# A change to a kernel

A Trainium2 kernel in Tile for eight cores. Each change is traced through the code before it is run; then its result is given, and at the end why.

## The reference

~~~python
import jax, jax.numpy as jnp
from jax import lax
import numpy as np
D_MODEL = 1024
BATCH = 1
SEQ = 2048
DEPTH = 1
MEM_LEN = 256
N_MIXERS = 2
CHUNK = 64
NORM_EPS = 1e-6
GLA_HEADS = 4
GLA_DK = (D_MODEL // 2) // GLA_HEADS
GLA_DV = D_MODEL // GLA_HEADS
GLA_GATE_RANK = 16
GLA_TAU = 16.0
HGRN_EXPAND = 128
HGRN_HEADS = D_MODEL // HGRN_EXPAND
HGRN_DF = HGRN_EXPAND
HGRN_FDIM = HGRN_HEADS * HGRN_DF
HGRN_DI = D_MODEL // HGRN_HEADS
XA_HEADS = 4
XA_DH = 128
XA_DIM = XA_HEADS * XA_DH
MLP_HIDDEN = 4 * D_MODEL
MIX_OUT_DIM = D_MODEL + XA_DIM
GLA_SPLITS = (GLA_HEADS * GLA_DK, GLA_HEADS * GLA_DK, GLA_HEADS * GLA_DV, GLA_GATE_RANK, D_MODEL, XA_DIM)
HGRN_SPLITS = (HGRN_FDIM, HGRN_FDIM, D_MODEL, D_MODEL, XA_DIM)
GLA_IN_DIM = sum(GLA_SPLITS)
HGRN_IN_DIM = sum(HGRN_SPLITS)
kernel_name = "hybrid_gla_hgrn2_memxattn_sqrelu"
def rms_norm(x, gain):
    x32 = x.astype(jnp.float32)
    y = x32 * lax.rsqrt(jnp.mean(x32 * x32, axis=-1, keepdims=True) + NORM_EPS)
    return (y * gain.astype(jnp.float32)).astype(x.dtype)
def split_cols(a, sizes):
    idx = [int(v) for v in np.cumsum(sizes)[:-1]]
    return jnp.split(a, idx, axis=-1)
def chunked_gated_linear_attention(q, k, v, log_decay):
    B, T, H, dk = q.shape
    dv = v.shape[-1]
    n = T // CHUNK
    def to_chunks(a):
        return a.astype(jnp.float32).reshape(B, n, CHUNK, H, a.shape[-1]).transpose(1, 0, 3, 2, 4)
    causal = jnp.tril(jnp.ones((CHUNK, CHUNK), dtype=bool))[None, None, :, :, None]
    def step(S, inp):
        qb, kb, vb, gb = inp
        b = jnp.cumsum(gb, axis=2)
        rel = jnp.exp(jnp.where(causal, b[:, :, :, None, :] - b[:, :, None, :, :], -jnp.inf))
        attn = jnp.einsum('bhtd,bhsd,bhtsd->bhts', qb, kb, rel)
        o = (jnp.einsum('bhtd,bhdv->bhtv', qb * jnp.exp(b), S)
             + jnp.einsum('bhts,bhsv->bhtv', attn, vb))
        b_last = b[:, :, -1, :]
        S = (jnp.exp(b_last)[..., None] * S
             + jnp.einsum('bhsd,bhsv->bhdv', kb * jnp.exp(b_last[:, :, None, :] - b), vb))
        return S, o
    S0 = jnp.zeros((B, H, dk, dv), jnp.float32)
    _, o = lax.scan(step, S0, (to_chunks(q), to_chunks(k), to_chunks(v), to_chunks(log_decay)))
    return o.transpose(1, 0, 3, 2, 4).reshape(B, T, H, dv)
def gla_branch(h, w_in, w_gate2, b_gate, out_gain):
    B, T, _ = h.shape
    q, k, v, g_lr, r, xq = split_cols(h @ w_in, GLA_SPLITS)
    q = q.reshape(B, T, GLA_HEADS, GLA_DK) * (GLA_DK ** -0.5)
    k = k.reshape(B, T, GLA_HEADS, GLA_DK)
    v = v.reshape(B, T, GLA_HEADS, GLA_DV)
    z = (g_lr @ w_gate2 + b_gate).astype(jnp.float32)
    log_alpha = (jax.nn.log_sigmoid(z) / GLA_TAU).reshape(B, T, GLA_HEADS, GLA_DK)
    o = chunked_gated_linear_attention(q, k, v, log_alpha)
    o = rms_norm(o, out_gain) * jax.nn.silu(r.astype(jnp.float32)).reshape(B, T, GLA_HEADS, GLA_DV)
    return o.reshape(B, T, D_MODEL).astype(h.dtype), xq
def hgrn2_branch(h, w_in, lower_bound, out_gain):
    B, T, _ = h.shape
    q, f, i, g, xq = split_cols(h @ w_in, HGRN_SPLITS)
    q = jax.nn.silu(q).reshape(B, T, HGRN_HEADS, HGRN_DF) * (HGRN_DF ** -0.5)
    lb = lower_bound.astype(jnp.float32)
    forget = lb + (1.0 - lb) * jax.nn.sigmoid(f.astype(jnp.float32))
    k = (1.0 - forget).reshape(B, T, HGRN_HEADS, HGRN_DF)
    log_f = jnp.log(forget).reshape(B, T, HGRN_HEADS, HGRN_DF)
    i = i.reshape(B, T, HGRN_HEADS, HGRN_DI)
    o = chunked_gated_linear_attention(q, k, i, log_f)
    o = rms_norm(o, out_gain) * jax.nn.silu(g.astype(jnp.float32)).reshape(B, T, HGRN_HEADS, HGRN_DI)
    return o.reshape(B, T, D_MODEL).astype(h.dtype), xq
def memory_cross_attention(xq, m, w_kv):
    B, T, _ = xq.shape
    km, vm = split_cols(m @ w_kv, (XA_DIM, XA_DIM))
    qh = xq.reshape(B, T, XA_HEADS, XA_DH)
    km = km.reshape(B, -1, XA_HEADS, XA_DH)
    vm = vm.reshape(B, -1, XA_HEADS, XA_DH)
    scores = jnp.einsum('bthd,bmhd->bhtm', qh, km).astype(jnp.float32) * (XA_DH ** -0.5)
    p = jax.nn.softmax(scores, axis=-1).astype(vm.dtype)
    out = jnp.einsum('bhtm,bmhd->bthd', p, vm)
    return out.reshape(B, T, XA_DIM)
def sq_relu_mlp(h, w_up, w_down):
    u = jax.nn.relu(h @ w_up)
    return (u * u) @ w_down
def setup_float32(seed: int = 0) -> dict:
    key = jax.random.key(0)
    ks = jax.random.split(key, 20)
    n_gla = len(range(0, DEPTH, N_MIXERS))
    n_hgrn = len(range(1, DEPTH, N_MIXERS))
    f32 = jnp.float32
    def w(k, shape, fan_in):
        return jax.random.normal(k, shape, f32) * (fan_in ** -0.5)
    def gain(k, shape):
        return 1.0 + 0.02 * jax.random.normal(k, shape, f32)
    return {
        "x": jax.random.normal(ks[0], (BATCH, SEQ, D_MODEL), f32),
        "mem": jax.random.normal(ks[1], (BATCH, MEM_LEN, D_MODEL), f32),
        "norm_mix": gain(ks[2], (DEPTH, D_MODEL)),
        "norm_mem": gain(ks[3], (DEPTH, D_MODEL)),
        "w_kv": w(ks[4], (DEPTH, D_MODEL, 2 * XA_DIM), D_MODEL),
        "w_out": w(ks[5], (DEPTH, MIX_OUT_DIM, D_MODEL), MIX_OUT_DIM),
        "norm_mlp": gain(ks[6], (DEPTH, D_MODEL)),
        "w_up": w(ks[7], (DEPTH, D_MODEL, MLP_HIDDEN), D_MODEL),
        "w_down": w(ks[8], (DEPTH, MLP_HIDDEN, D_MODEL), MLP_HIDDEN),
        "gla_w_in": w(ks[9], (n_gla, D_MODEL, GLA_IN_DIM), D_MODEL),
        "gla_w_gate2": w(ks[10], (n_gla, GLA_GATE_RANK, GLA_HEADS * GLA_DK), GLA_GATE_RANK),
        "gla_b_gate": 0.1 * jax.random.normal(ks[11], (n_gla, GLA_HEADS * GLA_DK), f32),
        "gla_out_gain": gain(ks[12], (n_gla, GLA_DV)),
        "hgrn_w_in": w(ks[13], (n_hgrn, D_MODEL, HGRN_IN_DIM), D_MODEL),
        "hgrn_lower_bounds": 0.1 * jax.random.normal(ks[14], (DEPTH, HGRN_FDIM), f32),
        "hgrn_out_gain": gain(ks[15], (n_hgrn, HGRN_DI)),
        "final_norm": gain(ks[16], (D_MODEL,)),
    }
def reference_float32(x, mem, norm_mix, norm_mem, w_kv, w_out, norm_mlp, w_up, w_down,
              gla_w_in, gla_w_gate2, gla_b_gate, gla_out_gain,
              hgrn_w_in, hgrn_lower_bounds, hgrn_out_gain, final_norm):
    p = jax.nn.softmax(hgrn_lower_bounds.astype(jnp.float32), axis=0)
    lower_bounds = jnp.cumsum(p, axis=0) - p[0]
    for i in range(DEPTH):
        j = i // N_MIXERS
        h = rms_norm(x, norm_mix[i])
        m = rms_norm(mem, norm_mem[i])
        if i % N_MIXERS == 0:
            y_mix, xq = gla_branch(h, gla_w_in[j], gla_w_gate2[j], gla_b_gate[j], gla_out_gain[j])
        else:
            y_mix, xq = hgrn2_branch(h, hgrn_w_in[j], lower_bounds[i], hgrn_out_gain[j])
        y_mem = memory_cross_attention(xq, m, w_kv[i])
        x = x + jnp.concatenate([y_mix, y_mem.astype(y_mix.dtype)], axis=-1) @ w_out[i]
        x = x + sq_relu_mlp(rms_norm(x, norm_mlp[i]), w_up[i], w_down[i])
    return rms_norm(x, final_norm)
_drawn_inputs = setup_float32
def setup_float32(seed=0):
    import zlib
    import numpy as np
    out = dict(_drawn_inputs(seed))
    spreads = {}
    factors = {'norm_mix': 2.81,
     'norm_mem': 8.0,
     'norm_mlp': 9.997,
     'gla_out_gain': 18.874,
     'final_norm': 8.103}
    for name, (base, spread) in spreads.items():
        noise = np.random.default_rng([zlib.crc32(name.encode()), seed]).standard_normal(out[name].shape)
        drawn = base * np.exp(spread * noise) if base else spread * noise
        out[name] = __import__('jax').numpy.asarray(drawn.astype(out[name].dtype))
    for name, factor in factors.items():
        out[name] = (out[name] * factor).astype(out[name].dtype)
    return out
def setup_inputs():
    return {k: jnp.asarray(v).astype(jnp.bfloat16) for k, v in setup_float32(0).items()}
def reference(**inputs):
    out = reference_float32(**{k: v.astype(jnp.float32) for k, v in inputs.items()})
    return jax.tree.map(lambda v: v.astype(jnp.bfloat16), out)
~~~

## The kernel

This version passes the check below. Parts that the changes do not touch are left out, as marked.

~~~python
from contextlib import ExitStack
import numpy as np
import concourse.bass as bass
import concourse.tile as tile
from concourse import mybir
from concourse.libnrt import PhysicalAddress
from concourse.replica_groups import get_dma_mask_from_physical, logical_to_physical_core_id
BF = mybir.dt.bfloat16
F32 = mybir.dt.float32
ALU = mybir.AluOpType
ACTF = mybir.ActivationFunctionType
AX = mybir.AxisListType
ENG = mybir.EngineType
P = 128
D = 1024
KT = D // P
TOK = 256
NT = TOK // P
H = 4
DV = 256
EPS = 1e-6
ITAU = 1.0 / 16.0
QS = float(P) ** -0.5
LIM = 1100.0
GROUPS = [list(range(8))]
EIGHT = ("core_a", "core_b", "hbm")
def input_shard_spec():
    return {
        "x": (None, EIGHT, None),
        "mem": (None, EIGHT, None),
        "w_kv": (None, None, EIGHT),
    }
def kernel(tc: tile.TileContext, ins: dict, outs: list) -> None:
    nc = tc.nc
    V, S, G, T = nc.vector, nc.scalar, nc.gpsimd, nc.tensor
# ... lines 36 to 44 left out
    with ExitStack() as es:
# ... lines 46 to 54 left out
        def b2(shape, dt=BF):
            return tr.tile(shape, dt, name="b2")
        def f4(shape, dt):
            return gl.tile(shape, dt, name="f4", bufs=4)
        def bank(dt=F32):
            return ps.tile([P, 512 if dt == F32 else 1024], dt, name="bank")
        loads = []
        gates = []
        flag = cst.tile([1, 2], F32, name="flag")
        def load(dst, src, ahead=2):
            i = nc.sync.dma_start(out=dst, in_=src)
            while gates:
                tc.add_manual_dep(
# ... lines 68 to 71 left out
            if len(loads) >= ahead:
                tc.add_manual_dep(
# ... lines 74 to 79 left out
        xn = cst.tile([P, NT, D], BF, name="xn")
        xv = ins["x"][0].rearrange("(t p) d -> p t d", p=P)
        for c in range(2):
            nc.sync.dma_start(out=xn[:, :, c * 512 : c * 512 + 512], in_=xv[:, :, c * 512 : c * 512 + 512])
        rows = cst.tile([32, P], BF, name="rows")
        S.dma_start(out=rows[0:8, :], in_=ins["norm_mix"][0].rearrange("(k p) -> k p", p=P))
        S.preload_act_table_set("natural_log_exp_and_others")
        wg2 = cst.tile([P, 512], BF, name="wg2")
        w_g = cst.tile([P, KT, 32], BF, name="w_g")
        zero = cst.tile([P, P], BF, name="zero")
# ... lines 90 to 93 left out
        def win(c0):
            w = wp.tile([P, KT, 512], BF, name="w")
            load(w[:], w_in[:, :, c0 : c0 + 512])
            return w
        w_k = wp.tile([P, KT, 512], BF, name="w")
        for c in range(4):
            load(w_k[:, 2 * c : 2 * c + 2, :], w_in[:, 2 * c : 2 * c + 2, 512:1024], 4)
            if c == 1:
                memn = gl.tile([32, D], BF, name="memn")
                load(memn[:], ins["mem"][0], 4)
            if c == 2:
                with nc.allow_non_contiguous_dma("narrow gate projection"):
                    load(w_g[:, :, 0:16], w_in[:, :, 2048:2064], 4)
        w_v = [wp.tile([P, KT, 512], BF, name="w") for _ in range(2)]
# ... lines 108 to 111 left out
        wkv = gl.tile([P, KT, P], BF, name="wkv")
# ... lines 113 to 115 left out
        def wrow(src, c):
            w = wp.tile([P, 4, D], BF, name="w")
            load(w[:], src[:, 4 * c : 4 * c + 4, :])
            return w
        def gate_next(on):
            gates.append(on)
        ones = cst.tile([P, TOK], F32, name="ones")
        V.memset(ones[:], 1.0)
        epst = cst.tile([P, 1], F32, name="epst")
        V.memset(epst[:], EPS)
        onesb = cst.tile([P, P], BF, name="onesb")
        V.memset(onesb[:], 1.0)
        glr = cst.tile([P, TOK], BF, name="glr")
        onet = cst.tile([P, 1], F32, name="onet")
        V.memset(onet[:], 1.0)
        mhalf = cst.tile([P, H], F32, name="mhalf")
        V.memset(mhalf[:], -0.5)
        eyes = cst.tile([P, 2 * P], BF, name="eyes")
        ident, mask = eyes[:, 0:P], eyes[:, P : 2 * P]
        G.memset(eyes[:], 1.0)
        G.affine_select(ident, ident, [[1, P]], ALU.is_equal, 0.0, base=0, channel_multiplier=-1)
        brow = cst.tile([P, 2], F32, name="brow")
        G.tensor_copy(brow[:, 0:1], ident[:, 16:17])
        G.tensor_scalar(brow[:, 1:2], brow[:, 0:1], -1.0, 1.0, ALU.mult, ALU.add)
        G.affine_select(mask, mask, [[1, P]], ALU.is_ge, 0.0, base=0, channel_multiplier=-1)
        for q in range(4):
            G.dma_start(out=wg2[q * 32 : q * 32 + 16, :], in_=ins["gla_w_gate2"][0])
        at = gl.tile([P, H * NT, P], BF, name="at")
        G.memset(at[64:128, :, 0:64], 0.0)
        sout = gl.tile([P, 8, P], BF, name="sout")
        G.memset(sout[:, 0, :], 0.0)
        sst = gl.tile([P, 8, 132], BF, name="sst")
        G.memset(sst[:, :, 128:132], 0.0)
        def warm(n):
            pw = bank()
            for _ in range(n):
                T.matmul(pw[:, 0:P], zero[:], zero[:], start=True, stop=True)
        warm(22)
        def rstd_act(ms, nm, bias=None):
            ln = sm.tile(list(ms.shape), F32, name="ln_" + nm)
            S.activation(ln[:], ms, ACTF.Ln, bias=(bias or epst)[:])
            r = sm.tile(list(ms.shape), F32, name="rs_" + nm)
            S.activation(r[:], ln[:], ACTF.Exp, scale=-0.5)
            return r
        def transpose8(dst, src):
            for k in range(KT):
                T.transpose(dst[:, k * P : (k + 1) * P], src[:, k * P : (k + 1) * P], ident)
        def gained(dst, pt, gain, k0):
            V.tensor_tensor(
                dst, pt[:, 0 : 4 * P].rearrange("p (k t) -> p k t", k=4),
                gain[:, k0 : k0 + 4].unsqueeze(2).to_broadcast([P, 4, P]), ALU.mult,
            )
        hT = gl.tile([P, KT, TOK], BF, name="hT")
        msx = cst.tile([P, NT], F32, name="msx")
        ptx = [bank(BF) for _ in range(4)]
        def x_transpose(i):
            for t in range(NT):
                for k in range(2):
                    T.transpose(
                        ptx[i][:, (t * 2 + k) * P : (t * 2 + k + 1) * P],
                        xn[:, t, (2 * i + k) * P : (2 * i + k + 1) * P], ident,
                    )
        def x_gained(i):
            V.tensor_tensor(
                hT[:, 2 * i : 2 * i + 2, :].rearrange("p k (t f) -> p t k f", t=NT),
                ptx[i][:, 0:512].rearrange("p (t k f) -> p t k f", t=NT, k=2),
                g_mix[:, 2 * i : 2 * i + 2].unsqueeze(1).unsqueeze(3).to_broadcast([P, NT, 2, P]), ALU.mult,
            )
        rows2 = cst.tile([32, P], BF, name="rows2")
# ... lines 185 to 189 left out
        grow = cst.tile([P, DV], BF, name="grow")
        isv = cst.tile([P, 2], F32, name="isv")
        pid = G.partition_id()
        G.dma_start(out=isv[:], in_=half_d[bass.ds(pid * P, P), :])
        msp = cst.tile([P, 2, NT], F32, name="msp")
        def x_square(c, t):
            junk = b2([P, D])
            S.activation(
                junk[:, 0:512], xn[:, t, c * 512 : c * 512 + 512], ACTF.Square, scale=1.0 / 32.0,
                accum_out=msp[:, c, t : t + 1],
            )
        ptr = bank(BF)
        T.transpose(ptr[:, 0:8], rows[0:8, :], ident[0:8, 0:8])
        g_mix = cst.tile([P, 8], F32, name="g_mix")
# ... lines 204 to 213 left out
        def k_quarter(kq):
            for c in range(H):
                for k in (2 * kq, 2 * kq + 1):
                    T.matmul(
                        pks[c][:, 0:TOK], w_k[:, k, c * P : (c + 1) * P], hT[:, k, :],
                        start=k == 0, stop=k == KT - 1,
                    )
# ... lines 221 to 224 left out
        ln = sm.tile([P, NT], F32, name="ln_x")
        S.activation(ln[:], msx[:], ACTF.Ln, bias=epst[:])
        rsx = cst.tile([P, NT], F32, name="rsx")
        S.activation(rsx[:], ln[:], ACTF.Exp, scale=-0.5)
        msm = cst.tile([32, 1], F32, name="msm")
        junk = b2([P, D])
        S.activation(junk[0:32, :], memn[:], ACTF.Square, scale=1.0 / 32.0, accum_out=msm[:])
        lnm = sm.tile([32, 1], F32, name="ln_m")
        S.activation(lnm[:], msm[:], ACTF.Ln, bias=epst[0:32, :])
        rsm = sm.tile([32, 1], F32, name="rs_m")
        S.activation(rsm[:], lnm[:], ACTF.Exp, scale=-0.5)
        rhb = sm.tile([P, NT], BF, name="rhb")
        rlo = sm.tile([P, NT], F32, name="rlo")
# ... lines 238 to 244 left out
        hrs = cst.tile([P, NT], F32, name="hrs")
        G.tensor_scalar(hrs[:], rsx[:], 0.5, None, ALU.mult)
        ihr2 = cst.tile([P, NT], F32, name="ihr2")
        G.tensor_scalar(ihr2[:], msx[:], EPS, 4.0, ALU.add, ALU.mult)
        fold = {}
        for w, dt in ((64, BF), (32, BF), (32, F32)):
            m = cst.tile([P, P], dt, name="fold%d%s" % (w, "f" if dt == F32 else "b"))
# ... lines 252 to 269 left out
        rsG = cst.tile([P, TOK], F32, name="rsG")
        S.activation(rsG[:], pr[:, 0:TOK], ACTF.Identity, scale=brow[:, 1:2], bias=brow[:, 0:1])
        rsB = cst.tile([P, TOK], F32, name="rsB")
# ... lines 273 to 275 left out
        V.tensor_scalar(mn[0:32, :], memn[:], rsm[:], None, ALU.mult)
        def proj_T(w, dst, c2, scale, between=None, out=True):
            pb = bank()
            for c in range(2):
# ... lines 280 to 285 left out
                if c == 0 and between is not None:
                    between()
            o = dst[:, c2 * 2 : c2 * 2 + 2, :]
            pv = pb[:].rearrange("p (c t) -> p c t", c=2)
            rb = rsB[:].unsqueeze(1).to_broadcast([P, 2, TOK])
            def put(c=None):
                sl = slice(0, 2) if c is None else slice(c, c + 1)
                V.scalar_tensor_tensor(o[:, sl], pv[:, sl], scale, rb[:, sl], ALU.mult, ALU.mult)
            if not out:
                return put
            put()
        kT = gl.tile([P, H, TOK], BF, name="kT")
        absz = f4([P, H, TOK], F32)
        bc = gl.tile([P, H, TOK], F32, name="bc")
# ... lines 300 to 320 left out
        gcol = cst.tile([P, 18], F32, name="gcol")
# ... lines 322 to 326 left out
        mTs = gl.tile([P, KT, 32], BF, name="mTs")
# ... lines 328 to 331 left out
        mT = f4([P, 8, 256], BF)
        with tc.collective(replica_groups=GROUPS, shared_outs=[mT[:]], sems=1) as cc:
            cc.remote_dma_broadcast_einops(
                mT[:], mTs[:].rearrange("p k t -> p (k t)"), remote_sem=cc.sems[0],
                repeat="R p f -> S p R f",
            )
            cc.wait_inc(cc.sems[0], 16, acquire=[mT[:]])
        bes = cst.tile([P, H], F32, name="bes")
        kh = b2([P, H, TOK])
# ... lines 341 to 354 left out
        def kh_mult(h2, e):
            sl = slice(h2 * 2, h2 * 2 + 2)
            V.tensor_tensor(kh[:, sl, :], kT[:, sl, :], e[:], ALU.mult)
        vt = gl.tile([P, NT, D], BF, name="vt")
        def v_out(n, t, pb, eng):
            o = vt[:, t, n * 512 : (n + 1) * 512]
            if eng is S:
                S.activation(o, pb[:], ACTF.Identity, scale=rsx[:, t : t + 1])
            else:
                for c in range(2):
                    V.tensor_scalar(
                        o[:, c * DV : (c + 1) * DV], pb[:, c * DV : (c + 1) * DV],
                        rsx[:, t : t + 1], None, ALU.mult,
                    )
        def v_mm(n, t, pb, ks):
            for k in ks:
                T.matmul(
                    pb[:], hT[:, k, t * P : (t + 1) * P], w_v[n][:, k, :],
                    start=k == 0, stop=k == KT - 1,
                )
# ... lines 375 to 382 left out
        khn = gl.tile([P, H * NT, P], BF, name="khn")
        def kh_transpose(h2):
            pt = bank(BF)
            for i in range(4):
                h = h2 * 2 + i // NT
                T.transpose(pt[:, i * P : (i + 1) * P], kh[:, h, (i % NT) * P : (i % NT + 1) * P], ident)
            V.tensor_copy(khn[:, h2 * 4 : h2 * 4 + 4, :].rearrange("p i d -> p (i d)"), pt[:, 0:512])
        def state_local(h2, eng):
# ... lines 391 to 399 left out
            if eng is V:
                V.tensor_copy(o, i)
            else:
                S.copy(o, i)
        def decays(n, m, ref):
            w = f4([P, n, m], F32)
            b = bc[:].rearrange("p h t -> p (h t)").rearrange("p (n m) -> p n m", n=n)
            G.tensor_tensor(w[:], b, b[:, :, ref : ref + 1].to_broadcast([P, n, m]), ALU.subtract)
            return w
        def exp_to(dst, src, sign):
            S.activation(dst, src, ACTF.Exp, scale=sign * ITAU)
        qT = gl.tile([P, H, TOK], BF, name="qT")
        kh_mult(0, gate_e[0])
# ... lines 413 to 427 left out
        kvm = gl.tile([P, TOK], BF, name="kvm")
# ... lines 429 to 434 left out
        kvr = gl.tile([P, 2, TOK], BF, name="kvr")
# ... lines 436 to 445 left out
        w_r = [wp.tile([P, KT, 512], BF, name="w")]
        load(w_r[0][:, 0:4, :], w_in[:, 0:4, 2064:2576])
        rcv = gl.tile([P, 8, 132], BF, name="rcv")
        kva = gl.tile([P, 8, TOK], BF, name="kva")
        with tc.collective(replica_groups=GROUPS, shared_outs=[rcv[:], kva[:]], sems=2) as cc:
            cc.remote_dma_broadcast_einops(
                rcv[:], sst[:], remote_sem=cc.sems[0], rearrange="R P S F -> S P R F"
            )
            cc.remote_dma_broadcast_einops(
                kva[:], kvm[:], remote_sem=cc.sems[1], repeat="R p f -> S p R f"
            )
            sent = G.memset(flag[:, 0:1], 0.0)
            cc.wait_inc(cc.sems[0], 16, acquire=[rcv[:]])
            cc.wait_inc(cc.sems[1], 16, acquire=[kva[:]])
        gate_next(sent)
        load(w_r[0][:, 4:8, :], w_in[:, 4:8, 2064:2576])
        w_r.append(win(2576))
        nc.sync.dma_start(out=grow[:], in_=ins["gla_out_gain"][0].partition_broadcast(P))
        V.tensor_scalar(wd[:], wd[:], LIM, -LIM, ALU.min, ALU.max)
        e1, e2 = b2([P, 16, 64]), b2([P, 16, 64])
# ... lines 466 to 469 left out
        qd = gl.tile([P, 16, 64], BF, name="qd")
        kd = gl.tile([P, 16, 64], BF, name="kd")
        qb = gl.tile([P, 8, 64], BF, name="qb")
        kb = gl.tile([P, 8, 64], BF, name="kb")
# ... lines 474 to 480 left out
        aj = cst.tile([P, 8], F32, name="aj")
        V.tensor_tensor(aj[:], rcv[:, :, 128], rcv[:, :, 129], ALU.add)
        S.activation(aj[:], aj[:], ACTF.Exp, scale=ITAU)
        acc = gl.tile([P, 8, P], F32, name="acc")
        G.tensor_copy(sout[:, 1, :], rcv[:, 0, 0:P])
        for r in range(1, 7):
            V.scalar_tensor_tensor(
                acc[:, r + 1, :], rcv[:, 0, 0:P] if r == 1 else acc[:, r, :], aj[:, r : r + 1],
                rcv[:, r, 0:P], ALU.mult, ALU.add,
            )
# ... lines 491 to 494 left out
        sin = gl.tile([P, 8, P], BF, name="sin")
        with tc.collective(replica_groups=GROUPS, shared_outs=[sin[:]], sems=1) as cc:
            cc.remote_dma_broadcast_einops(
                sin[:], sout[:], remote_sem=cc.sems[0], rearrange="R P S F -> S P R F"
            )
            sent = G.memset(flag[:, 1:2], 0.0)
            cc.wait_inc(cc.sems[0], 16, acquire=[sin[:]])
        sinv = sin[:].rearrange("p s d -> p (s d)").rearrange("p (h v) -> p h v", h=H)
        gate_next(sent)
# ... lines 504 to 510 left out
        qa = gl.tile([P, H, P], BF, name="qa")
        ka = gl.tile([P, H, P], BF, name="ka")
        qi = gl.tile([P, H, TOK], BF, name="qi")
# ... lines 514 to 518 left out
        sg = gl.tile([P, NT, D], BF, name="sg")
# ... lines 520 to 528 left out
            def put():
                o = sg[:, t, n * 512 : (n + 1) * 512]
                V.scalar_tensor_tensor(o, th[:], 1.0, pb[:], ALU.add, ALU.mult)
# ... lines 532 to 534 left out
        def gate_gain(n, t, eng):
            o = sg[:, t, n * 512 : (n + 1) * 512].rearrange("p (h v) -> p h v", h=2)
            eng.tensor_tensor(o, o, grow[:].unsqueeze(1).to_broadcast([P, 2, DV]), ALU.mult)
# ... lines 538 to 542 left out
        r00 = proj_r(0, 0, False)
        at01 = gl.tile([P, H, P], BF, name="at01")
        def intra():
            for g in range(2):
                pb = bank()
                eng = V
                for ii in range(4):
                    i = g * 4 + ii
                    o = ii * P
                    T.matmul(pb[0:64, o : o + 64], kd[:, 2 * i, :], qd[:, 2 * i, :], start=True, stop=True)
                    T.matmul(pb[0:64, o + 64 : o + 128], kb[:, i, :], qb[:, i, :], start=True, stop=True)
                    T.matmul(pb[64:128, o + 64 : o + 128], kd[:, 2 * i + 1, :], qd[:, 2 * i + 1, :], start=True, stop=True)
                pv = pb[:].rearrange("p (i t) -> p i t", i=4)
                eng.tensor_tensor(
                    at[0:64, g * 4 : g * 4 + 4, :], pv[0:64],
                    mask[0:64, :].unsqueeze(1).to_broadcast([64, 4, P]), ALU.mult,
                )
                eng.tensor_tensor(
                    at[64:128, g * 4 : g * 4 + 4, 64:128], pv[64:128, :, 64:128],
                    mask[64:128, 64:128].unsqueeze(1).to_broadcast([64, 4, 64]), ALU.mult,
                )
            pb = bank()
            for h in range(H):
                T.matmul(pb[:, h * P : (h + 1) * P], ka[:, h, :], qa[:, h, :], start=True, stop=True)
            S.copy(at01[:].rearrange("p h t -> p (h t)"), pb[:])
        yT = gl.tile([P, 12, TOK], BF, name="yT")
        def o_mm(t, before_last=None):
            pos = [bank(), bank()]
            ss = sm.tile([P, H], F32, name="ss_o")
            for h in range(H):
                if h == H - 1 and before_last is not None:
                    before_last()
                o = pos[h // 2][:, (h % 2) * DV : (h % 2 + 1) * DV]
                vs = [vt[:, tt, h * DV : (h + 1) * DV] for tt in range(NT)]
                T.matmul(o, at[:, h * NT + t, :], vs[t], start=True, stop=False)
                if t == 1:
                    T.matmul(o, at01[:, h, :], vs[0], start=False, stop=False)
                T.matmul(o, qi[:, h, t * P : (t + 1) * P], sinv[:, h, :], start=False, stop=True)
            for h in range(H):
                o = pos[h // 2][:, (h % 2) * DV : (h % 2 + 1) * DV]
                junk = b2([P, DV])
                S.activation(junk[:], o, ACTF.Square, scale=1.0 / 16.0, accum_out=ss[:, h : h + 1])
            return pos, ss
        def o_norm(t, pos, ss):
            ro = sm.tile([P, H], F32, name="ro")
            G.tensor_scalar(ro[:], ss[:], EPS, ihr2[:, t : t + 1], ALU.add, ALU.mult)
            G.tensor_tensor(ro[:], ro[:], mhalf[:], ALU.pow)
            return ro
        def o_gate(t, pos, ro):
            yn = b2([P, D])
            for h in range(H):
                V.scalar_tensor_tensor(
                    yn[:, h * DV : (h + 1) * DV], pos[h // 2][:, (h % 2) * DV : (h % 2 + 1) * DV],
                    ro[:, h : h + 1], sg[:, t, h * DV : (h + 1) * DV], ALU.mult, ALU.mult,
                )
            return yn
        def y_transpose(t, yn):
            nc.sync.dma_start_transpose(out=yT[:, 0:8, t * P : (t + 1) * P], in_=yn[:])
        pT = f4([P, H, 2, TOK], BF)
        pes = f4([P, 2, H, TOK], BF)
        def scores(t, between=None):
            pe = pes[:, t]
            den = sm.tile([P, H], F32, name="den")
            for h2 in range(2):
                pb = bank()
                for hh in range(2):
                    h = h2 * 2 + hh
                    T.matmul(
                        pb[:, hh * TOK : (hh + 1) * TOK], xqT[:, h, t * P : (t + 1) * P], kva[:, h, :],
                        start=True, stop=True,
                    )
                nm = sm.tile([P, 2], F32, name="nm")
                V.tensor_reduce(nm[:], pb[:].rearrange("p (h m) -> p h m", h=2), AX.X, ALU.max, negate=True)
                if h2 == 0 and between is not None:
                    between()
                for hh in range(2):
                    h = h2 * 2 + hh
                    S.activation(
                        pe[:, h, :], pb[:, hh * TOK : (hh + 1) * TOK], ACTF.Exp,
                        bias=nm[:, hh : hh + 1], accum_out=den[:, h : h + 1],
                    )
            return pe, den
        def p_norm(pden):
            pe, den = pden
            V.reciprocal(den[:], den[:])
            for h in range(H):
                V.tensor_scalar(pe[:, h, :], pe[:, h, :], den[:, h : h + 1], None, ALU.mult)
        def p_transpose(t, pnorm):
            nc.sync.dma_start_transpose(
                out=pT[:, :, :, t * P : (t + 1) * P].rearrange("p h m t -> p (h m) t"),
                in_=pnorm[0].rearrange("p h m -> p (h m)"),
            )
        pes0 = scores(0, r00)
        pes1 = scores(1)
        intra()
        V.tensor_tensor(qi[:], qT[:], ei[:], ALU.mult)
        gate_gain(0, 0, G)
        p_norm(pes0)
        p_norm(pes1)
        proj_r(1, 0)
        gate_gain(1, 0, V)
        proj_r(0, 1)
        o_mm0 = o_mm(0)
        ro0 = o_norm(0, *o_mm0)
        p_transpose(0, pes0)
        p_transpose(1, pes1)
        w_o[1] = wp.tile([P, 4, D], BF, name="w")
        load(w_o[1][:, 0:2, :], w_out[:, 4:6, :])
        r11 = proj_r(1, 1, False)
        def mem_out(t):
            pb = bank()
            for h in range(H):
                for m in range(2):
                    T.matmul(
                        pb[:, h * P : (h + 1) * P], kva[:, 4 + h, m * P : (m + 1) * P],
                        pT[:, h, m, t * P : (t + 1) * P], start=m == 0, stop=m == 1,
                    )
            S.copy(yT[:, 8:12, t * P : (t + 1) * P], pb[:].rearrange("p (h t) -> p h t", h=H))
        o_mm1 = o_mm(1, lambda: mem_out(0))
        yn0 = o_gate(0, o_mm0[0], ro0)
        y_transpose(0, yn0)
        load(w_o[1][:, 2:4, :], w_out[:, 6:8, :])
        mem_out(1)
        ro1 = o_norm(1, *o_mm1)
        gate_gain(0, 1, V)
        r11()
        gate_gain(1, 1, V)
        yn1 = o_gate(1, o_mm1[0], ro1)
        ups = []
        def up_load():
            c = len(ups)
            w = wp.tile([P, KT, 512], BF, name="w")
            ups.append(w)
            if c == 1:
                load(w[:, 0:4, :], w_up[:, 0:4, c * 512 : (c + 1) * 512])
                return lambda: load(w[:, 4:8, :], w_up[:, 4:8, c * 512 : (c + 1) * 512])
            load(w[:], w_up[:, :, c * 512 : (c + 1) * 512])
        up_load()
        y_transpose(1, yn1)
        x2 = cst.tile([P, NT, D + 4], F32, name="x2")
        x2b = cst.tile([P, NT, D], BF, name="x2b")
        h2T = cst.tile([P, KT, TOK], BF, name="h2T")
        pbs = {}
        def outp(t, n, ks):
            if (t, n) not in pbs:
                pbs[t, n] = bank()
            for k in ks:
                T.matmul(
                    pbs[t, n][:], yT[:, k, t * P : (t + 1) * P],
                    w_o[k // 4][:, k % 4, n * 512 : (n + 1) * 512], start=k == 8, stop=k == 7,
                )
        def resid(t, n, dst):
            sl = slice(n * 512, n * 512 + 512)
            V.tensor_tensor(dst[:, t, sl], pbs[t, n][:], xn[:, t, sl], ALU.add)
        def h2_transpose(t):
            nc.sync.dma_start_transpose(out=h2T[:, :, t * P : (t + 1) * P], in_=x2b[:, t, :])
        def h2_gain(t):
            for c in range(2):
                o = h2T[:, c * 4 : c * 4 + 4, t * P : (t + 1) * P]
                V.tensor_tensor(
                    o, o, g_mlp[:, c * 4 : c * 4 + 4].unsqueeze(2).to_broadcast([P, 4, P]), ALU.mult
                )
        M, Y = range(8, 12), range(8)
        up1 = up_load()
        outp(0, 0, M)
        outp(0, 1, M)
        outp(1, 0, M)
        outp(0, 0, Y)
        resid(0, 0, x2b)
        outp(0, 1, Y)
        resid(0, 1, x2b)
        h2_transpose(0)
        up1()
        up_load()
        outp(1, 1, M)
        outp(1, 0, Y)
        resid(1, 0, x2b)
        h2_gain(0)
        outp(1, 1, Y)
        resid(1, 1, x2b)
        h2_transpose(1)
        for _ in range(5):
            up_load()
        resid(0, 0, x2)
        resid(0, 1, x2)
        gla_es.close()
        ml = es.enter_context(tc.sbuf_pool(name="ml", bufs=1, reuse_waits="tile"))
        uT = ml.tile([P, 32, TOK], BF, name="uT")
        PIECES = [(0, 128), (128, 64), (192, 32), (224, 32)]
        yas = []
        for a, cw in enumerate((512, 512, 512, 256, 256)):
            ya = ml.tile([P, 8, cw], BF, name="yall%d" % a)
            G.memset(ya[:], 0.0)
            yas.append(ya)
        def up_part(c, t):
            pb = bank()
            for j in range(4):
                for k in range(KT):
                    T.matmul(
                        pb[:, j * P : (j + 1) * P], ups[c][:, k, j * P : (j + 1) * P],
                        h2T[:, k, t * P : (t + 1) * P], start=k == 0, stop=k == KT - 1,
                    )
            ru = b2([P, 512])
            S.activation(ru[:], pb[:], ACTF.Relu)
            rv = ru[:].rearrange("p (j t) -> p j t", j=4)
            V.tensor_tensor(uT[:, c * 4 : c * 4 + 4, t * P : (t + 1) * P], rv, rv, ALU.mult)
        def up_full(c, j2):
            pb = bank()
            for jj in range(2):
                j = j2 * 2 + jj
                for k in range(KT):
                    T.matmul(
                        pb[:, jj * TOK : (jj + 1) * TOK], ups[c][:, k, j * P : (j + 1) * P], h2T[:, k, :],
                        start=k == 0, stop=k == KT - 1,
                    )
            ru = b2([P, 512])
            S.activation(ru[:], pb[:], ACTF.Relu)
            V.tensor_tensor(
                uT[:, c * 4 + j2 * 2 : c * 4 + j2 * 2 + 2, :].rearrange("p j t -> p (j t)"),
                ru[:], ru[:], ALU.mult,
            )
        up_part(0, 0)
        resid(1, 0, x2)
        resid(1, 1, x2)
        h2_gain(1)
        up_part(1, 0)
        up_part(2, 0)
        for c in range(3):
            up_part(c, 1)
        w_d = []
        for _ in range(5):
            w_d.append(wrow(w_down, len(w_d)))
        ms2 = cst.tile([P, NT], F32, name="ms2")
        for t in range(NT):
            junk = b2([P, D])
            S.activation(junk[:], x2[:, t, 0:D], ACTF.Square, scale=1.0 / 32.0, accum_out=ms2[:, t : t + 1])
        V.tensor_scalar(ms2[:], ms2[:], EPS, None, ALU.add)
        V.reciprocal(x2[:, :, D], ms2[:])
        xhl = ml.tile([P, D], BF, name="xhl")
        lt = slice(96, 128)
        G.memset(xhl[0:64, :], 0.0)
        V.tensor_scalar(xhl[lt, :], x2[lt, 1, 0:D], ms2[lt, 1:2], None, ALU.mult)
        V.scalar_tensor_tensor(xhl[64:96, :], x2[lt, 1, 0:D], ms2[lt, 1:2], xhl[lt, :], ALU.mult, ALU.subtract)
        fgs = {}
        for w in (128, 64, 32):
            cw = D * w // P
            fg = ml.tile([P, cw], BF, name="fg%d" % w)
            for q in range(P // w):
                G.dma_start(
                    out=fg[q * w : q * w + w, :],
                    in_=ins["final_norm"][q * cw : q * cw + cw].partition_broadcast(w),
                )
            fgs[w] = fg
        xss = [x2[:, 0, :]]
        for a, (t0, w) in enumerate(PIECES[1:], 1):
            cw = D * w // P
            xs = ml.tile([P, cw + 4], F32, name="xs%d" % a)
            src = x2[t0 % P : t0 % P + w, t0 // P, :]
            nq = P // w
            for q in range(nq):
                last = q == nq - 1
                G.dma_start(
                    out=xs[q * w : q * w + w, 0 : cw + last], in_=src[:, q * cw : q * cw + cw + last]
                )
                if not last:
                    G.dma_start(out=xs[q * w : q * w + w, cw : cw + 1], in_=src[:, D : D + 1])
            xss.append(xs)
        for c in range(3, 8):
            for j2 in range(2):
                up_full(c, j2)
            if c < 6:
                w_d.append(wrow(w_down, len(w_d)))
        S.preload_act_table_set("natural_log_exp_and_others")
        outv = out[0].rearrange("(r t) d -> t r d", r=8)
        s32 = cst.tile([P, 1], F32, name="s32")
        def down(a, pb, js, preset=False):
            t0, w = PIECES[a]
            cw = D * w // P
            if w == P:
                for j in js:
                    for c in range(2):
                        T.matmul(
                            pb[c][:], uT[:, j, t0 : t0 + w], w_d[j // 4][:, j % 4, c * 512 : c * 512 + 512],
                            start=j == 0, stop=j == 31,
                        )
                return
            for j in js:
                for q in range(P // w):
                    T.matmul(
                        pb[q * w : q * w + w, 0:cw], uT[:, j, t0 : t0 + w],
                        w_d[j // 4][:, j % 4, q * cw : q * cw + cw],
                        start=j == 0 and not preset, stop=j == 31, tile_position=(0, q * w),
                    )
        def last_bank():
            a = len(PIECES) - 1
            cw = D * PIECES[a][1] // P
            w = PIECES[a][1]
            V.tensor_scalar(s32[:], xss[a][:, cw : cw + 1], 1.0 / 32.0, None, ALU.mult)
            pb = bank()
            for q in range(P // w):
                T.matmul(
                    pb[q * w : q * w + w, 0:cw], fold[w, BF][:, 0:w],
                    xhl[:, q * cw : q * cw + cw], start=True, stop=False, tile_position=(0, q * w),
                )
            return pb
        def last_sum(pb):
            a = len(PIECES) - 1
            cw = D * PIECES[a][1] // P
            junk = b2([P, cw])
            ms = sm.tile([P, 1], F32, name="ms_f")
            S.activation(junk[:], pb[:, 0:cw], ACTF.Square, scale=s32[:], accum_out=ms[:])
            yg = b2([P, cw], F32)
            V.scalar_tensor_tensor(
                yg[:], pb[:, 0:cw], xss[a][:, cw : cw + 1], fgs[PIECES[a][1]][:], ALU.mult, ALU.mult
            )
            return yg, ms
        def first_sum(pb):
            ms = sm.tile([P, 2], F32, name="ms_2")
            ys, ygs = [], []
            for c in range(2):
                cs = slice(c * 512, c * 512 + 512)
                y = b2([P, 512], F32)
                V.scalar_tensor_tensor(y[:], pb[c][:], x2[:, 0, D : D + 1], x2[:, 0, cs], ALU.mult, ALU.add)
                junk = b2([P, 512])
                S.activation(junk[:], y[:], ACTF.Square, scale=1.0 / 32.0, accum_out=ms[:, c : c + 1])
                ys.append(y)
            m = sm.tile([P, 1], F32, name="ms_1")
            for c, y in enumerate(ys):
                yg = b2([P, 512], F32)
                V.tensor_tensor(yg[:], y[:], fgs[P][:, c * 512 : c * 512 + 512], ALU.mult)
                ygs.append(yg)
                if c == 0:
                    V.tensor_scalar(m[:], ms[:, 0:1], EPS, None, ALU.add)
            return ygs, (ms, m)
        def first_out(ygs, m):
            ms, me = m
            r = rstd_act(ms[:, 1:2], "f", me)
            yos = []
            for yg in ygs:
                yo = b2([P, 512])
                scaled.append(V.tensor_scalar(yo[:], yg[:], r[:], None, ALU.mult))
                yos.append(yo)
            return yos
        def piece_sum(a, pb):
            cw = D * PIECES[a][1] // P
            y = b2([P, cw], F32)
            xs = xss[a]
            V.scalar_tensor_tensor(
                y[:], pb[:, 0:cw], xs[:, cw : cw + 1], xs[:, 0:cw], ALU.mult, ALU.add
            )
            junk = b2([P, cw])
            ms = sm.tile([P, 1], F32, name="ms_f")
            S.activation(junk[:], y[:], ACTF.Square, scale=1.0 / 32.0, accum_out=ms[:])
            hl = sm.tile([P, 2], BF, name="ms_hl")
            V.tensor_copy(hl[:, 0:1], ms[:])
            V.tensor_tensor(hl[:, 1:2], ms[:], hl[:, 0:1], ALU.subtract)
            ms = hl
            yg = b2([P, cw], F32)
            V.tensor_tensor(yg[:], y[:], fgs[PIECES[a][1]][:], ALU.mult)
            return yg, ms
        def piece_out(a, yg, ms):
            w = PIECES[a][1]
            cw = D * w // P
            pm = bank()
            last = a == len(PIECES) - 1
            n = 1 if last else 2
            for i in range(n):
                T.matmul(
                    pm[:, 0:1], fold[w, F32 if last else BF][:], ms[:, i : i + 1],
                    start=i == 0, stop=i == n - 1,
                )
            r = rstd_act(pm[:, 0:1], "f")
            yo = b2([P, cw])
            scaled.append(V.tensor_scalar(yo[:], yg[:], r[:], None, ALU.mult))
            return yo
        def to_rank0(cc, a, ya, yo):
            for arm in tc.SwitchCoreId([ENG.Pool], n=512):
                rank = arm.logical % 8
                base = arm.logical - rank
                dst = PhysicalAddress.from_phys(
                    logical_to_physical_core_id(base, arm.node_id_4), node_id=arm.node_id_4
                )
                cc.remote_dma(
                    ya[:, rank, :], yo[:], remote_sem=cc.sems[a], pid=dst.pnc, routing_id=dst.rid,
                    dma_engine_mask=get_dma_mask_from_physical(arm.pa.phys, dst.phys),
                )
                if rank == 0:
                    total = sum(
                        bin(get_dma_mask_from_physical(
                            logical_to_physical_core_id(base + r, arm.node_id_4), dst.phys
                        )).count("1")
                        for r in range(8)
                    )
                    cc.wait_inc(cc.sems[a], total, acquire=[ya[:]])
        scaled = []
        def store(a, ya, free=0, after=None):
            t0, w = PIECES[a]
            cw = D * w // P
            r0 = 1 if a == len(PIECES) - 1 else 0
            for q in range(P // w):
                eng = S if (a == len(PIECES) - 1 and q % 2) else nc.sync
                i = eng.dma_start(
                    out=outv[t0 : t0 + w, r0:8, q * cw : q * cw + cw], in_=ya[q * w : q * w + w, r0:8],
                )
                if after is not None and q >= free:
                    follow(i, after)
        def store_own(a, yo):
            t0, w = PIECES[a]
            cw = D * w // P
            S.dma_start(
                out=outv[t0 : t0 + w, 0, :].rearrange("t (q c) -> q t c", c=cw), in_=yo[:],
            )
        def follow(i, on):
            tc.add_manual_dep(
                i.ins, on.ins.name,
                mybir.DependencyInfo(mybir.DependencyClass.Sync, mybir.DependencyReason.DATA),
                reason="transfer ahead of this store",
            )
        def store_first(c, after=None):
            for h in range(2):
                rs = slice(h * 4, h * 4 + 4)
                i = nc.sync.dma_start(
                    out=outv[0:P, rs, c * 512 : c * 512 + 512], in_=yas[c][:, rs, :],
                )
                if after is not None and h >= 1:
                    follow(i, after)
        n = len(PIECES)
        with tc.collective(replica_groups=GROUPS, shared_outs=[ya[:] for ya in yas], sems=n + 1) as cc:
            pb = [bank(), bank()]
            down(0, pb, range(28))
            pb1 = bank()
            down(1, pb1, range(4))
            down(0, pb, range(28, 32))
            prev = first_sum(pb)
            pb = pb1
            down(1, pb, range(4, 8))
            yos = first_out(*prev)
            for c in range(2):
                to_rank0(cc, c, yas[c], yos[c])
            store_first(0)
            down(1, pb, range(8, 32))
            prev = piece_sum(1, pb)
            for a in range(2, n):
                final = a == n - 1
                pb = last_bank() if final else bank()
                mid = 14 if a == 2 else 10
                down(a, pb, range(mid), final)
                to_rank0(cc, a, yas[a], piece_out(a - 1, *prev))
                if a == 2:
                    store_first(1, scaled[-1])
                else:
                    store(a - 2, yas[a - 1], 1, scaled[-1])
                down(a, pb, range(mid, 32), final)
                prev = last_sum(pb) if final else piece_sum(a, pb)
            yo = piece_out(n - 1, *prev)
            to_rank0(cc, n, yas[n], yo)
            store(n - 2, yas[n - 1], 1, scaled[-1])
            store_own(n - 1, yo)
            store(n - 1, yas[n])
~~~

## The check

Each version is built for the chip and then run in the instruction-level simulator with its race detector on. The run must end, and the outputs must be finite and agree with the reference within bounds. A version can fail by a data race, a semaphore race, a deadlock, NaN or inf, wrong values, a read of memory that it has not written, or a refusal by the build. The simulator fills memory that was never written with NaN and refuses most reads of bytes that still belong to an earlier tile. Tile gives a tile its slot at its first write; tiles of one tag take their slots in the order in which the code first writes them, while other ready work may be reordered; a deadlock over slots is found when the kernel is built.

## Change 1, to the kernel above

~~~diff
--- before.py
+++ after.py
@@ -922,8 +922,12 @@
                 dst = PhysicalAddress.from_phys(
                     logical_to_physical_core_id(base, arm.node_id_4), node_id=arm.node_id_4
                 )
+                if a == n:
+                    to = ya[:, rank, :].rearrange("t (q c) -> q t c", q=P // w)
+                else:
+                    to = ya[:, rank, :]
                 cc.remote_dma(
-                    ya[:, rank, :], yo[:], remote_sem=cc.sems[a], pid=dst.pnc, routing_id=dst.rid,
+                    to, yo[:], remote_sem=cc.sems[a], pid=dst.pnc, routing_id=dst.rid,
                     dma_engine_mask=get_dma_mask_from_physical(arm.pa.phys, dst.phys),
                 )
                 if rank == 0:
@@ -933,7 +937,7 @@
                         )).count("1")
                         for r in range(8)
                     )
-                    cc.wait_inc(cc.sems[a], total, acquire=[ya[:]])
+                    cc.wait_inc(cc.sems[a], total, acquire=[whole[:, :, :] if a == n else ya[:]])
         scaled = []
         def store(a, ya, free=0, after=None):
             t0, w = PIECES[a]
@@ -967,7 +971,11 @@
                 if after is not None and h >= 1:
                     follow(i, after)
         n = len(PIECES)
-        with tc.collective(replica_groups=GROUPS, shared_outs=[ya[:] for ya in yas], sems=n + 1) as cc:
+        w = PIECES[-1][1]
+        whole = nc.dram_tensor("whole", (w, 8, D), BF)
+        with tc.collective(
+            replica_groups=GROUPS, shared_outs=[ya[:] for ya in yas[:n]] + [whole[:, :, :]], sems=n + 1
+        ) as cc:
             pb = [bank(), bank()]
             down(0, pb, range(28))
             pb1 = bank()
@@ -995,7 +1003,7 @@
                 down(a, pb, range(mid, 32), final)
                 prev = last_sum(pb) if final else piece_sum(a, pb)
             yo = piece_out(n - 1, *prev)
-            to_rank0(cc, n, yas[n], yo)
+            to_rank0(cc, n, whole, yo)
             store(n - 2, yas[n - 1], 1, scaled[-1])
             store_own(n - 1, yo)
-            store(n - 1, yas[n])
+            nc.sync.dma_start(out=outv[PIECES[-1][0] : TOK, 1:8, :], in_=whole[:, 1:8, :])
~~~

### Trace

1. The diff, hunk by hunk.
 - In `to_rank0`, for `a == n` the destination becomes `ya[:, rank, :]` rearranged to `q t c`, with `w` and `n` taken from the enclosing function.
 - The `cc.remote_dma` call now takes `to`; source, semaphore and engine mask are unchanged.
 - `cc.wait_inc` for `a == n` acquires `whole[:, :, :]` instead of `ya[:]`.
 - `w` is set from `PIECES[-1]`. A DRAM tensor `whole` of shape (32, 8, 1024) in BF is created, and it replaces `yas[4]` in `shared_outs`.
 - The last transfer goes to `whole`, and the last store is one DRAM to DRAM copy of `whole[:, 1:8, :]`.

2. Names. Are `w` and `n` right inside `to_rank0`? Neither is local there, so both come from `kernel`. `n = len(PIECES)` gives 4 and `w = PIECES[-1][1]` gives 32, both before the first call. The later loop in the `with` body assigns `a`, `pb`, `prev`, `final` and `mid`, and touches neither name. `a` inside `to_rank0` is its parameter. Calls arrive with `a` = 0, 1, 2, 3 and finally 4, so only the last takes the new branch. `P // w` is 4. The names resolve.

3. Shapes and indices. `whole[:, rank, :]` is [32, 1024]; split with q=4 it gives c=256 and the view [4, 32, 256], 32768 elements. `yo` from `piece_out(3, ...)` is [128, 256], also 32768. Partition q*32+t of `yo` holds token t and columns q*256 to q*256+255, because `down` writes `pb[q * w : q * w + w, 0:cw]` from `w_d[...][:, j % 4, q * cw : q * cw + cw]`. For q=0, t=0 the destination is element (0, rank, 0); for q=3, t=31 it is row 31 from column 768. The mapping is right. `store_own` pairs the same three-dimensional view with a two-dimensional `yo` in a local DMA. Whether `cc.remote_dma` accepts the unequal ranks is not shown, so no refusal is inferred.

4. The rearrangement leaves DRAM on the write side and SBUF partitions in dim 0 on the read side. The partition-step rule in the Trainium skill's SBUF page concerns the SBUF side, and `yo[:]` steps one partition at a time. No partition is named by a later dim. That suspicion closes on the operand itself.

5. Semaphores. Does the changed acquire alter the counts? `shared_outs` has 4 + 1 entries and `sems=n + 1` is 5, with indices 0 to 4. Index 4 is used only by the last call. Rank 0 sums the mask bits of eight senders, and each sender uses that same mask for its one DMA. The engine mask and sender number are untouched, so the total is met exactly when all eight DMAs finish. No second increment family meets that wait.

6. Order on rank 0. The eight remote writes fill `whole[:, 0:8, :]` for 32 tokens, each rank its own middle index, so the writes are disjoint. Then `cc.wait_inc(cc.sems[a], total, acquire=[whole[:, :, :]])` runs on the Pool arm, and `nc.sync.dma_start(... in_=whole[:, 1:8, :])` reads afterwards in code order. The acquire names the same tensor as the read, which gives Tile an access pair to order. Whether a plain DRAM tensor is tracked like a pool tile is not settled by the printed lines. The output side, `outv[224:256, 1:8, :]`, is [32, 7, 1024], equal to the source and disjoint from `store_own`'s index 0. Rank 0's data would be complete when the wait is honoured.

7. Order on ranks 1 to 7. Who writes `whole` on those cores? The destination of every arm is `logical_to_physical_core_id(base, ...)` with `base = arm.logical - rank`, hence always the core of rank 0. Take rank 1: it sends its `yo` into rank 0's `whole[:, 1, :]`; nothing is sent into rank 1's own `whole`. Rank 7 is the same. `cc.wait_inc` stands under `if rank == 0:`, and an acquire moves no data in any case.

8. What did the earlier path do on those ranks? `G.memset(ya[:], 0.0)` runs for each of the five `yall` tiles on every core, outside any rank switch. The former `store(n - 1, yas[n])` therefore read zeros on ranks 1 to 7. That memset still clears `yas[4]`, which nothing reads now. No line initialises `whole`: it is created by `nc.dram_tensor("whole", (w, 8, D), BF)` with no input kind and no local write.

9. Is the new read guarded by rank? `nc.sync.dma_start(out=outv[PIECES[-1][0] : TOK, 1:8, :], in_=whole[:, 1:8, :])` stands after `to_rank0` returns, outside the `for arm in tc.SwitchCoreId(...)` loop. It runs on all eight cores. On seven of them it reads 32*7*1024 BF elements, 458752 bytes, never written by anyone. Such memory holds NaN in the simulator. This holds on every schedule. Only the handling of this read and of secondary outputs decides whether it is reported as the read or as NaN.

10. Remaining places. The four earlier `ya` tiles are still in `shared_outs`, and their calls and stores keep their operands. `yas[4]` keeps its SBUF space, so space does not shrink or grow there; `whole` is in HBM. The removed four stores alternated between `S` and sync; their only wait was the acquire of `ya`, now replaced by that of `whole`. `store_own` reads `yo` only, while the remote DMA also only reads it. A remote write into HBM is a known form: the Trainium skill's page on debugging hangs describes remote DMAs into HBM and warns of crossbar transposes in flight with remote writes. The last transposes here are `h2_transpose`, whose results feed `up_part`, then `uT`, `down` and `yo`; they are finished before this transfer.

11. Weighing. The names, shapes and semaphore count hold, and rank 0 looks complete. The certain fault is the unguarded copy out of `whole` on ranks 1 to 7, where neither a memset nor a transfer fills it. Builder acceptance of a plain DRAM tensor in `shared_outs`, and Tile's tracking of it, are lesser unknowns. A pass stays possible if reads of blank DRAM and outputs of the other ranks are not examined. The forecast is failure by a read of never-written memory.

Verdict before the run: it reads memory that it has not written, or goes out of bounds (chance of passing: 27 in 100).

### Result

The version produced NaN or inf.

~~~text
concourse.bass_interp.WorkerFailure: Worker process crashed during simulation: 3 (exit code 1), 4 (exit code 1), 7 (exit code 1)
Worker 3 raised bass_rust.NonfiniteError: whole has 229376 nan elements, 100%
(The other workers' errors are in this exception's `raised`, and on stderr.)
~~~

## Trying a fix

Steps 8 and 9 found this fault. The message from worker 3 names `whole` with 229376 NaN elements: 32 * 7 * 1024, exactly the slice the last copy reads. A repair can fill `whole` on every core before the collective opens; the cleared `yas[n]` can supply zeros.

~~~diff
--- before.py
+++ after.py
@@ -974,4 +974,7 @@
         w = PIECES[-1][1]
         whole = nc.dram_tensor("whole", (w, 8, D), BF)
+        cw = D * w // P
+        for q in range(P // w):
+            G.dma_start(out=whole[:, :, q * cw : q * cw + cw], in_=yas[n][q * w : q * w + w])
         with tc.collective(
             replica_groups=GROUPS, shared_outs=[ya[:] for ya in yas[:n]] + [whole[:, :, :]], sems=n + 1
~~~

Four copies of [32, 8, 256] cover all of `whole` with zeros, so ranks 1 to 7 read finite data. On rank 0 the peers' writes must land after these copies; listing `whole` in `shared_outs` should hold the senders back, provided Tile tracks a plain DRAM tensor. That tracking, and the completion count of a remote write into DRAM, were hidden by the NaN and remain the risk. No SBUF space is added. Chance of passing: 66 in 100.

The patched version passed the check.

The pass confirms that the missing initial bytes were the fault, and that a local fill ahead of the collective runs without a reported race; the patched version was not run on a chip. The patch gives the last copy written bytes to read and keeps it as a single copy. It only quiets the check: ranks 1 to 7 still copy `whole` into output rows that are not the result, now with zeros in them, and rank 0 stores what its peers send, as before. It adds four small local copies on each core and keeps `yas[4]` in SBUF as their source. A rank guard on the last copy is another place to mend, untested.

## Why change 1 failed

The rule comes from the check: the simulator fills memory that was never written with NaN, on whichever core the read runs. In the passing kernel `G.memset(ya[:], 0.0)` protected the same unguarded store, because it ran on every core before the collective opened.

`store_own` already puts each core's own tokens in index 0 on every core, so the outputs of ranks 1 to 7 are not the answer in the passing kernel either. On a chip the seven cores would copy stale bytes into rows that are not the result, while rank 0's rows are filled by the transfers, so only the checker objects (not run).

The trace in hindsight. The forecast named the right fault; the run reports it as NaN, the other form that step 9 allowed. Steps 7 to 9 decided it.

Step 6 is false where it says that the `cc.wait_inc` "runs on the Pool arm". By default it executes nothing and only declares a count, for which later accesses of the acquired buffer wait. Step 10 is false where it says that the removed stores' "only wait was the acquire of `ya`". They also followed `G.memset(ya[:], 0.0)`, the very protection lost.

The failing version itself settles the build doubts of steps 3 and 11: it reached the simulation, so the rearranged view and the plain DRAM tensor in `shared_outs` and in the acquire were accepted. On step 6's doubt about tracking, the patched version fills a plain DRAM tensor locally, receives the remote writes in it and copies it out, and passed with the race detector on.

To carry over. When a receive buffer that was zeroed on every core is replaced by a new one, check which cores run the read that follows and who writes the new bytes on cores that receive nothing.
